# Transformer block joining latent attention and gated linear attention

A Trainium2 kernel in Tile, and a series of changes to it. Each change is traced through the code, then its result is given.

The kernel handles the 1024 tokens in two halves of 512; each half runs a gated-linear-attention phase over four heads, a latent-attention phase over eight heads, and a final gated projection with normalization. Weights other than `wgate` stream through the rotating pools `wraw`, `whi` and `wlo`; each is split into a rounded high part and a remainder, and `mm3` adds three TensorE products per pair into PSUM. ScalarE does the activations and high-part copies, VectorE and GpSimd the remainders and elementwise work, and DMAs issued from `nc.sync` and `nc.gpsimd` move data, including spills to DRAM tiles such as `ugd`, `vsp` and `ksp`. Phase pools open and close on stacks, so their SBUF and PSUM space is used again by the next phase. The scheduler derives all semaphores from tile accesses, and a slot passes to a new tile only after every access of the earlier one.

## The inputs

The reference program's inputs, by name, type and shape:

~~~text
x: float32 [1, 1024, 1024]
positions: int32 [1, 1024]
g_in: float32 [1, 1024]
w_in: float32 [1, 1024, 6320]
g_q: float32 [1, 384]
w_uq: float32 [1, 384, 768]
g_kv: float32 [1, 256]
w_ukv: float32 [1, 256, 1024]
w_gla_gate: float32 [1, 16, 512]
b_gla_gate: float32 [1, 512]
g_gla: float32 [1, 256]
w_proj_mla: float32 [1, 512, 1024]
w_proj_gla: float32 [1, 1024, 1024]
w_out: float32 [1, 1024, 1024]
g_final: float32 [1024]
~~~

## The kernel

This version passes the check below.

~~~python
from contextlib import ExitStack
import concourse.bass as bass
import concourse.tile as tile
from concourse import mybir
from concourse._compat import with_exitstack
F32 = mybir.dt.float32
F32R = mybir.dt.float32r
BF16 = mybir.dt.bfloat16
I32 = mybir.dt.int32
AF = mybir.ActivationFunctionType
ALU = mybir.AluOpType
PSUM = bass.MemoryType.PSUM
DRAM = bass.MemoryType.DRAM
P = 128
D = 1024
T = 1024
TH = 512
KT = 8
EPS = 1e-6
HEADS = 8
SCALE = 96 ** -0.5
DKS = 128 ** -0.5
NEG = -1e30
V_GIN, V_GQ, V_GKV, V_GGLA, V_B, V_FREQ, V_SGN = 0, 8, 11, 13, 15, 19, 20
NVEC = 22
U_MISC, U_Q, U_K, U_ZG, U_CQ, U_CKV, U_ZM, U_GM, U_GG = 0, 1, 5, 9, 17, 20, 22, 26, 34
NUNIT = 42
INV2PI = 0.15915494309189535
MAGIC = 12582912.0
C1 = 6.28125
C2 = 0.0019350051879882812
C3 = 3.0199159819e-07
PI_CLAMP = 3.1415925
HALF_PI = 1.5707963267948966
@with_exitstack
def hybrid_mla_gla_block_kernel(ctx: ExitStack, tc: tile.TileContext, x, xt, pos, vec, gfin, wf, wv, wgate,
                                wuqr, wqk, wuv, wpm, wpg, wo, idn_d, msk_d, rst_d, onh_d, spread_d, out):
    nc = tc.nc
    R = lambda ap: ap.bitcast(F32)
    def pool(name, bufs=1, space=None, stack=ctx, **kw):
        if space is not None:
            kw["space"] = space
        return stack.enter_context(tc.tile_pool(name=name, bufs=bufs, **kw))
    def mk(pl, shape, dt, tag, bufs=None):
        kw = {} if bufs is None else {"bufs": bufs}
        return pl.tile(shape, dt, tag=tag, name=tag, **kw)
    cst = pool("cst")
    wrp = pool("wraw", 3)
    whp = pool("whi", 3)
    wlp = pool("wlo", 2)
    xgp = pool("xg")
    up = pool("u")
    dram = pool("spill", 1, DRAM)
    pj = pool("pj", 3, PSUM)
    state = {"n": 0}
    def load_w(src, shape, lo_engine=None):
        n = shape[0] * shape[1] if len(shape) == 2 else shape[0] * shape[1] * shape[2]
        def view(t):
            f = t[:, 0:n]
            if len(shape) == 2:
                return f.rearrange("p (a b) -> p a b", a=shape[0])
            return f.rearrange("p (a b c) -> p a b c", a=shape[0], b=shape[1])
        raw = mk(wrp, [P, 1024], F32, "wraw")
        nc.sync.dma_start(out=view(raw), in_=src)
        hi = mk(whp, [P, 1024], F32R, "whi")
        nc.scalar.copy(out=hi[:, 0:n], in_=raw[:, 0:n])
        lo = mk(wlp, [P, 1024], F32R, "wlo")
        eng = lo_engine or nc.vector
        eng.tensor_tensor(out=lo[:, 0:n], in0=raw[:, 0:n], in1=R(hi[:, 0:n]), op=ALU.subtract)
        return view(hi), view(lo)
    def mm3(ps, pairs):
        n = len(pairs)
        for i, ((ah, al), (bh, bl)) in enumerate(pairs):
            nc.tensor.matmul(out=ps, lhsT=ah, rhs=bh, start=(i == 0), stop=False)
            nc.tensor.matmul(out=ps, lhsT=ah, rhs=bl, start=False, stop=False)
        for i, ((ah, al), (bh, bl)) in enumerate(pairs):
            nc.tensor.matmul(out=ps, lhsT=al, rhs=bh, start=False, stop=(i == n - 1))
    def split(hi, lo, src, lo_engine=None):
        nc.scalar.copy(out=hi, in_=src)
        (lo_engine or nc.vector).tensor_tensor(out=lo, in0=src, in1=R(hi), op=ALU.subtract)
    vecs = mk(cst, [P, NVEC], F32, "vecs")
    nc.sync.dma_start(out=vecs, in_=vec)
    def vcol(base, i=0):
        return vecs[:, base + i:base + i + 1]
    def load_xg(h):
        xh = mk(xgp, [P, KT, TH], F32R, "xh")
        xl = mk(xgp, [P, KT, TH], F32R, "xl")
        for kp in range(4):
            raw = mk(wrp, [P, 1024], F32, "wraw")
            rv = raw.rearrange("p (a b) -> p a b", a=2)
            nc.sync.dma_start(out=rv, in_=xt[h, kp])
            for a in range(2):
                kt = 2 * kp + a
                nc.scalar.activation(xh[:, kt, :], rv[:, a, :], AF.Copy, scale=vcol(V_GIN, kt))
                nc.vector.scalar_tensor_tensor(out=xl[:, kt, :], in0=rv[:, a, :], scalar=vcol(V_GIN, kt),
                                               in1=R(xh[:, kt, :]), op0=ALU.mult, op1=ALU.subtract)
        return xh, xl
    xg = {0: load_xg(0)}
    w_misc = {0: load_w(wf[U_MISC], (8, 128))}
    idn = mk(cst, [P, P], F32, "idn")
    nc.sync.dma_start(out=idn, in_=idn_d)
    idr = mk(cst, [P, P], F32R, "idr")
    nc.vector.tensor_copy(out=idr, in_=idn)
    gates_raw = mk(wrp, [P, 1024], F32, "wraw")
    nc.sync.dma_start(out=gates_raw[0:96, 0:512], in_=wgate)
    wgs = mk(cst, [P, 512], F32R, "wgs")
    nc.scalar.copy(out=wgs[0:96, :], in_=gates_raw[0:96, 0:512])
    nc.vector.tensor_tensor(out=wgs[64:96, :], in0=gates_raw[64:96, 0:512], in1=R(wgs[64:96, :]), op=ALU.subtract)
    rst = mk(cst, [P, TH], F32, "rst")
    nc.sync.dma_start(out=rst, in_=rst_d)
    msk = mk(cst, [P, 3, P], F32, "msk")
    nc.sync.dma_start(out=msk, in_=msk_d)
    onh_raw = mk(wrp, [P, 1024], F32, "wraw")
    nc.sync.dma_start(out=onh_raw[:, 0:256], in_=onh_d)
    onh = mk(cst, [P, 256], F32R, "onh")
    nc.vector.tensor_copy(out=onh, in_=onh_raw[:, 0:256])
    spr_raw = mk(wrp, [P, 1024], F32, "wraw")
    nc.sync.dma_start(out=spr_raw[0:16, 0:512], in_=spread_d)
    spr = mk(cst, [16, 4, P], F32R, "spr")
    nc.vector.tensor_copy(out=spr, in_=spr_raw[0:16, 0:512].rearrange("p (a b) -> p a b", a=4))
    onec = mk(cst, [P, 1], F32, "onec")
    nc.vector.memset(onec, 1.0)
    one2 = mk(cst, [P, 2], F32, "one2")
    nc.vector.memset(one2, 1.0)
    hpi = mk(cst, [P, 1], F32, "hpi")
    nc.vector.memset(hpi, HALF_PI)
    mhalf = mk(cst, [P, 8], F32, "mhalf")
    nc.vector.memset(mhalf, -0.5)
    ggh = mk(cst, [P, 2], F32, "ggh")
    nc.vector.tensor_scalar(out=ggh, in0=vecs[:, V_GGLA:V_GGLA + 2], scalar1=0.5, scalar2=None, op0=ALU.mult)
    junk = mk(cst, [P, D], BF16, "junk")
    gst = [mk(cst, [P, 256], F32, f"gst{g}") for g in range(4)]
    ugd = dram.tile([8, P, TH], F32, tag="ugd", name="ugd")
    vsp = dram.tile([P, 4, HEADS, P], F32R, tag="vsp", name="vsp")
    ksp = dram.tile([HEADS, 64, 2, TH], F32R, tag="ksp", name="ksp")
    def rsqrt_cols(dst, ssq, inv_n):
        n = ssq.shape[-1]
        ms = mk(up, [P, n], F32, f"ms{n}", bufs=2)
        nc.vector.tensor_scalar(out=ms, in0=ssq, scalar1=inv_n, scalar2=EPS, op0=ALU.mult, op1=ALU.add)
        nc.gpsimd.tensor_tensor(out=dst, in0=ms, in1=mhalf[:, 0:n], op=ALU.pow)
    def bcast_row(cols, dst):
        ps = mk(pj, [P, TH], F32, "pj")
        for t in range(4):
            nc.tensor.matmul(out=ps[:, t * P:(t + 1) * P], lhsT=cols[:, t:t + 1].broadcast_to([P, P]), rhs=idn,
                             start=True, stop=True)
        nc.scalar.copy(out=dst, in_=ps)
    for h in range(2):
        ssq = mk(up, [P, 4], F32, "ssq")
        for t in range(4):
            xr = mk(wrp, [P, 1024], F32, "wraw")
            nc.sync.dma_start(out=xr, in_=x[h, t])
            nc.scalar.activation(junk, xr, AF.Square, accum_out=ssq[:, t:t + 1])
        rcol = mk(up, [P, 4], F32, "rcol")
        rsqrt_cols(rcol, ssq, 1.0 / D)
        rbc = mk(up, [P, TH], F32, "rbc")
        bcast_row(rcol, rbc)
        xh, xl = xg.pop(h) if h in xg else load_xg(h)
        def proj(w, nk=KT):
            wh, wl = w
            ps = mk(pj, [P, TH], F32, "pj")
            mm3(ps, [((wh[:, k, :], wl[:, k, :]), (xh[:, k, :], xl[:, k, :])) for k in range(nk)])
            return ps
        def silu2(ps, dst, tmp_pool):
            zr = mk(tmp_pool, [P, TH], F32, "zr")
            nc.vector.tensor_tensor(out=zr, in0=ps, in1=rbc, op=ALU.mult)
            th = mk(tmp_pool, [P, TH], F32, "th")
            nc.scalar.activation(th, zr, AF.Tanh, scale=0.5)
            nc.vector.scalar_tensor_tensor(out=dst, in0=th, scalar=onec, in1=zr, op0=ALU.add, op1=ALU.mult)
        krr = mk(up, [P, TH], F32, "krr")
        with ExitStack() as gs:
            gp = pool("gla", 1, stack=gs)
            gp2 = pool("gla2", 2, stack=gs)
            gps = pool("glaps", 1, PSUM, stack=gs)
            ps = proj(w_misc.pop(h) if h in w_misc else load_w(wf[U_MISC], (8, 128)))
            al = mk(gp, [P, TH], F32, "al")
            nc.vector.tensor_tensor(out=al[0:96], in0=ps[0:96], in1=rbc[0:96], op=ALU.mult)
            nc.vector.tensor_tensor(out=krr[96:128], in0=ps[96:128], in1=rbc[96:128], op=ALU.mult)
            stk = mk(gp, [P, TH], F32R, "stk")
            nc.scalar.copy(out=stk[0:96], in_=al[0:96])
            nc.vector.tensor_tensor(out=stk[32:64], in0=al[32:64], in1=R(stk[32:64]), op=ALU.subtract)
            S = []
            for g in range(4):
                gx = mk(pj, [P, TH], F32, "pj")
                nc.tensor.matmul(out=gx, lhsT=wgs[0:96, g * P:(g + 1) * P], rhs=stk[0:96, :], start=True, stop=True)
                ab = mk(gp, [P, TH], F32, "ab")
                nc.scalar.activation(ab, gx, AF.Abs, bias=vcol(V_B, g))
                nc.scalar.activation(ab, ab, AF.Exp, scale=-1.0)
                nc.scalar.activation(ab, ab, AF.Ln, bias=onec)
                mn = mk(gp, [P, TH], F32, "mn")
                nc.vector.tensor_scalar(out=mn, in0=gx, scalar1=vcol(V_B, g), scalar2=0.0, op0=ALU.add, op1=ALU.min)
                nc.gpsimd.tensor_tensor(out=mn, in0=ab, in1=mn, op=ALU.subtract)
                s = mk(gp, [P, 4, P], F32, f"S{g}")
                nc.vector.tensor_tensor_scan(out=s.rearrange("p a b -> p (a b)"), data0=rst, data1=mn, initial=0.0,
                                             op0=ALU.mult, op1=ALU.add)
                S.append(s)
            for g in range(4):
                s = S[g]
                rel = mk(gp, [P, 4, P], F32, "rel")
                nc.vector.tensor_tensor(out=rel, in0=s, in1=s[:, :, 63:64].broadcast_to([P, 4, P]), op=ALU.subtract)
                relf = rel.rearrange("p a b -> p (a b)")
                dex = mk(gp2, [P, 5, 1], F32, "dex")
                nc.vector.tensor_copy(out=dex[:, 0:1, :], in_=s[:, 0:1, 63:64])
                nc.vector.tensor_tensor(out=dex[:, 1:4, :], in0=rel[:, 0:3, 127:128], in1=s[:, 1:4, 63:64], op=ALU.add)
                nc.vector.tensor_copy(out=dex[:, 4:5, :], in_=rel[:, 3:4, 127:128])
                dec = mk(gp2, [P, 5], F32, "dec")
                nc.scalar.activation(dec, dex.rearrange("p a b -> p (a b)"), AF.Exp, scale=-1.0 / 16)
                ep = mk(gp, [P, TH], F32, "ep")
                nc.scalar.activation(ep, relf, AF.Exp, scale=-1.0 / 16)
                en = mk(gp, [P, TH], F32, "en")
                nc.scalar.activation(en, relf, AF.Exp, scale=1.0 / 16)
                nc.gpsimd.tensor_tensor(out=ep, in0=ep, in1=rbc, op=ALU.mult)
                nc.gpsimd.tensor_tensor(out=en, in0=en, in1=rbc, op=ALU.mult)
                ps = proj(load_w(wf[U_Q + g], (8, 128)))
                qi = mk(gp, [P, TH], F32, "qi")
                nc.vector.scalar_tensor_tensor(out=qi, in0=ps, scalar=DKS, in1=ep, op0=ALU.mult, op1=ALU.mult)
                qh = mk(gp2, [P, TH], F32R, "qh")
                ql = mk(gp2, [P, TH], F32R, "ql")
                split(qh, ql, qi, nc.gpsimd)
                ps = proj(load_w(wf[U_K + g], (8, 128)))
                ki = mk(gp, [P, TH], F32, "ki")
                nc.vector.tensor_tensor(out=ki, in0=ps, in1=en, op=ALU.mult)
                kh = mk(gp2, [P, TH], F32R, "kh")
                kl = mk(gp2, [P, TH], F32R, "kl")
                split(kh, kl, ki, nc.gpsimd)
                va = load_w(wv[g, 0], (4, 256))
                vb = load_w(wv[g, 1], (4, 256))
                vh = mk(gp2, [P, 4, 256], F32R, "vh")
                vl = mk(gp2, [P, 4, 256], F32R, "vl")
                for tp in range(2):
                    ps = mk(pj, [P, 2, 256], F32, "pj")
                    for a in range(2):
                        t = 2 * tp + a
                        ts_ = slice(t * P, (t + 1) * P)
                        prs = [((xh[:, k, ts_], xl[:, k, ts_]), ((va if k < 4 else vb)[0][:, k % 4, :],
                                                                 (va if k < 4 else vb)[1][:, k % 4, :]))
                               for k in range(KT)]
                        mm3(ps[:, a, :], prs)
                    for a in range(2):
                        t = 2 * tp + a
                        nc.scalar.activation(vh[:, t, :], ps[:, a, :], AF.Copy, scale=rcol[:, t:t + 1])
                        nc.vector.scalar_tensor_tensor(out=vl[:, t, :], in0=ps[:, a, :], scalar=rcol[:, t:t + 1],
                                                       in1=R(vh[:, t, :]), op0=ALU.mult, op1=ALU.subtract)
                tp_ = mk(gps, [P, TH], F32, "tr")
                for c in range(4):
                    cs = slice(c * P, (c + 1) * P)
                    nc.tensor.transpose(out=tp_[:, cs], in_=ki[:, cs], identity=idn)
                kth = mk(gp, [P, TH], F32R, "kth")
                ktl = mk(gp, [P, TH], F32R, "ktl")
                split(kth, ktl, tp_)
                aps = mk(gps, [P, 4, P], F32, "at")
                for c in range(4):
                    cs = slice(c * P, (c + 1) * P)
                    mm3(aps[:, c, :], [((kh[:, cs], kl[:, cs]), (qh[:, cs], ql[:, cs]))])
                at = mk(gp, [P, 4, P], F32, "at")
                nc.vector.tensor_tensor(out=at, in0=aps, in1=msk[:, 0:1, :].broadcast_to([P, 4, P]), op=ALU.mult)
                ath = mk(gp, [P, 4, P], F32R, "ath")
                atl = mk(gp, [P, 4, P], F32R, "atl")
                split(ath, atl, at, nc.gpsimd)
                st, sh, sl = None, None, None
                if h == 1:
                    st = mk(gp2, [P, 256], F32, "st")
                    nc.vector.tensor_scalar(out=st, in0=gst[g], scalar1=dec[:, 0:1], scalar2=None, op0=ALU.mult)
                    sh = mk(gp2, [P, 256], F32R, "sh")
                    sl = mk(gp2, [P, 256], F32R, "sl")
                    split(sh, sl, st)
                oraw = mk(gp2, [P, 4, 256], F32, "oraw")
                oss = mk(gp2, [P, 4], F32, "oss")
                for cp in range(2):
                    ups = mk(gps, [P, 2, 256], F32, "ups")
                    ops = mk(gps, [P, 2, 256], F32, "ops", bufs=2)
                    for a in range(2):
                        c = 2 * cp + a
                        cs = slice(c * P, (c + 1) * P)
                        if not (h == 1 and c == 3):
                            mm3(ups[:, a, :], [((kth[:, cs], ktl[:, cs]), (vh[:, c, :], vl[:, c, :]))])
                        prs = [((ath[:, c, :], atl[:, c, :]), (vh[:, c, :], vl[:, c, :]))]
                        if sh is not None:
                            prs.append(((qh[:, cs], ql[:, cs]), (sh, sl)))
                        mm3(ops[:, a, :], prs)
                        nc.scalar.copy(out=oraw[:, c, :], in_=ops[:, a, :])
                        nc.scalar.activation(junk[:, 0:256], oraw[:, c, :], AF.Square, accum_out=oss[:, c:c + 1])
                        if h == 1 and c == 3:
                            continue
                        sm = mk(gp2, [P, 256], F32, "sm")
                        if st is None:
                            nc.vector.tensor_copy(out=sm, in_=ups[:, a, :])
                        else:
                            nc.vector.tensor_tensor(out=sm, in0=ups[:, a, :], in1=st, op=ALU.add)
                        if c == 3:
                            nc.vector.tensor_scalar(out=gst[g], in0=sm, scalar1=dec[:, 4:5], scalar2=None, op0=ALU.mult)
                        else:
                            st = mk(gp2, [P, 256], F32, "st")
                            nc.vector.tensor_scalar(out=st, in0=sm, scalar1=dec[:, c + 1:c + 2], scalar2=None,
                                                    op0=ALU.mult)
                            sh = mk(gp2, [P, 256], F32R, "sh")
                            sl = mk(gp2, [P, 256], F32R, "sl")
                            split(sh, sl, st)
                orn = mk(gp2, [P, 4], F32, "orn")
                rsqrt_cols(orn, oss, 1.0 / 256)
                for c in range(4):
                    nc.gpsimd.tensor_scalar(out=oraw[:, c, :], in0=oraw[:, c, :], scalar1=orn[:, c:c + 1], scalar2=None,
                                            op0=ALU.mult)
                for vt in range(2):
                    f = 2 * g + vt
                    zps = proj(load_w(wf[U_ZG + f], (8, 128)))
                    sz = mk(gp, [P, TH], F32, "sz")
                    silu2(zps, sz, gp)
                    otp = mk(gps, [P, TH], F32, "tr")
                    for c in range(4):
                        nc.tensor.transpose(out=otp[:, c * P:(c + 1) * P], in_=oraw[:, c, vt * P:(vt + 1) * P],
                                            identity=idn)
                    uo = mk(gp2, [P, TH], F32, "uo")
                    nc.vector.scalar_tensor_tensor(out=uo, in0=otp, scalar=ggh[:, vt:vt + 1], in1=sz,
                                                   op0=ALU.mult, op1=ALU.mult)
                    nc.sync.dma_start(out=ugd[f], in_=uo)
        um = mk(up, [P, 4, TH], F32, "um")
        with ExitStack() as as_:
            ap = pool("att", 1, stack=as_)
            aps_ = pool("attps", 1, PSUM, stack=as_)
            nk = 4 * (h + 1)
            ps_ = as_.enter_context(ExitStack())
            pp = pool("pre", 1, stack=ps_)
            pi = mk(pp, [P, TH], I32, "pi")
            nc.sync.dma_start(out=pi, in_=pos[:, h * TH:(h + 1) * TH].broadcast_to([P, TH]))
            ang = mk(pp, [P, TH], F32, "ang")
            nc.vector.tensor_copy(out=ang, in_=pi)
            nc.vector.tensor_scalar(out=ang, in0=ang, scalar1=vcol(V_FREQ), scalar2=None, op0=ALU.mult)
            tn = mk(pp, [P, TH], F32, "tn")
            nc.vector.tensor_scalar(out=tn, in0=ang, scalar1=INV2PI, scalar2=MAGIC, op0=ALU.mult, op1=ALU.add)
            nc.vector.tensor_scalar(out=tn, in0=tn, scalar1=MAGIC, scalar2=None, op0=ALU.subtract)
            for c in (C1, C2, C3):
                nc.vector.scalar_tensor_tensor(out=ang, in0=tn, scalar=-c, in1=ang, op0=ALU.mult, op1=ALU.add)
            nc.vector.tensor_scalar(out=ang, in0=ang, scalar1=PI_CLAMP, scalar2=-PI_CLAMP, op0=ALU.min, op1=ALU.max)
            nc.vector.scalar_tensor_tensor(out=tn, in0=ang, scalar=-1.0, in1=ang, op0=ALU.mult, op1=ALU.max)
            sn = mk(pp, [P, TH], F32, "sn")
            nc.scalar.activation(sn, ang, AF.Sin, scale=vcol(V_SGN))
            cn = mk(pp, [P, TH], F32, "cn")
            nc.scalar.activation(cn, tn, AF.Sin, scale=-1.0, bias=hpi)
            def latent(u0, n, gbase, width, tag):
                raws = mk(pp, [P, 3, TH], F32, "craw")
                sq = mk(pp, [P, TH], F32, "csq")
                for i in range(n):
                    ps = proj(load_w(wf[u0 + i], (8, 128)))
                    nc.vector.tensor_copy(out=raws[:, i, :], in_=ps)
                    if i == 0:
                        nc.scalar.activation(sq, raws[:, i, :], AF.Square)
                    else:
                        s2 = mk(pp, [P, TH], F32, "csq2")
                        nc.scalar.activation(s2, raws[:, i, :], AF.Square)
                        nc.gpsimd.tensor_tensor(out=sq, in0=sq, in1=s2, op=ALU.add)
                cps = mk(pj, [P, TH], F32, "pj")
                for t in range(4):
                    nc.tensor.matmul(out=cps[:, 2 * t:2 * t + 2], lhsT=sq[:, t * P:(t + 1) * P], rhs=one2,
                                     start=True, stop=True)
                f1 = mk(pp, [P, 4], F32, "f1")
                nc.vector.tensor_tensor(out=f1, in0=rcol, in1=rcol, op=ALU.mult)
                f2 = mk(pp, [P, 4], F32, "f2")
                nc.vector.tensor_tensor(out=f2.unsqueeze(2), in0=cps[:, 0:8].rearrange("p (a b) -> p a b", b=2)[:, :, 0:1],
                                        in1=f1.unsqueeze(2), op=ALU.mult)
                f3 = mk(pp, [P, 4], F32, "f3")
                rsqrt_cols(f3, f2, 1.0 / width)
                nc.vector.tensor_tensor(out=f3, in0=f3, in1=rcol, op=ALU.mult)
                fb = mk(pp, [P, TH], F32, "fb")
                bcast_row(f3, fb)
                hi = mk(ap, [P, n, TH], F32R, "chi" + tag)
                lo = mk(ap, [P, n, TH], F32R, "clo" + tag)
                for i in range(n):
                    nc.vector.scalar_tensor_tensor(out=raws[:, i, :], in0=raws[:, i, :], scalar=vcol(gbase, i), in1=fb,
                                                   op0=ALU.mult, op1=ALU.mult)
                    split(hi[:, i, :], lo[:, i, :], raws[:, i, :], nc.gpsimd)
                return hi, lo
            kvh, kvl = latent(U_CKV, 2, V_GKV, 256, "k")
            qqh, qql = latent(U_CQ, 3, V_GQ, 384, "q")
            def rotate(raw, rows):
                sw = mk(pp, [P, TH], F32, "sw")
                nc.vector.stream_shuffle(out=sw[rows], in_=raw[rows], mask=[(i + 16) % 32 for i in range(32)])
                nc.gpsimd.tensor_tensor(out=sw[rows], in0=sw[rows], in1=sn[rows], op=ALU.mult)
                nc.vector.tensor_tensor(out=raw[rows], in0=raw[rows], in1=cn[rows], op=ALU.mult)
                nc.vector.tensor_tensor(out=raw[rows], in0=raw[rows], in1=sw[rows], op=ALU.add)
            kb = [mk(ap, [P, 2, T], F32R, f"kb{i}") for i in range(2)]
            rotate(krr, slice(96, 128))
            krs = mk(pp, [P, 2, TH], F32R, "krs")
            split(krs[96:128, 0, :], krs[96:128, 1, :], krr[96:128])
            tks = slice(h * TH, (h + 1) * TH)
            for i in range(2):
                nc.scalar.copy(out=kb[i][64:96, :, tks], in_=R(krs[96:128]))
                if h == 1:
                    nc.gpsimd.dma_start(out=kb[i][64:96, :, 0:TH], in_=krsp)
                nc.vector.tensor_copy(out=kb[i][96:98, 0, 0:nk * P], in_=onec[96:98].broadcast_to([2, nk * P]))
            if h == 0:
                krsp = dram.tile([32, 2, TH], F32R, tag="krsp", name="krsp")
                nc.gpsimd.dma_start(out=krsp, in_=krs[96:128])
            w = load_w(wuqr, (2, 3, 128))
            qr = mk(ap, [P, 2, 2, TH], F32R, "qr")
            for j in range(2):
                ps = mk(pj, [P, TH], F32, "pj")
                mm3(ps, [((w[0][:, j, k, :], w[1][:, j, k, :]), (qqh[:, k, :], qql[:, k, :])) for k in range(3)])
                qrr = mk(pp, [P, TH], F32, "qrr")
                nc.scalar.copy(out=qrr, in_=ps)
                rotate(qrr, slice(0, P))
                split(qr[:, j, 0, :], qr[:, j, 1, :], qrr)
            vm = mk(ap, [P, 4, HEADS, P], F32R, "vm")
            w = load_w(wuv, (2, 512))
            for t in range(4):
                ts_ = slice(t * P, (t + 1) * P)
                ps = mk(pj, [P, TH], F32, "pj")
                mm3(ps, [((kvh[:, k, ts_], kvl[:, k, ts_]), (w[0][:, k, :], w[1][:, k, :])) for k in range(2)])
                pv = ps.rearrange("p (a b) -> p a b", a=HEADS)
                nc.scalar.copy(out=vm[:, t, :, 0:64], in_=pv)
                nc.vector.tensor_tensor(out=vm[:, t, :, 64:128], in0=pv, in1=R(vm[:, t, :, 0:64]), op=ALU.subtract)
            if h == 0:
                nc.gpsimd.dma_start(out=vsp, in_=vm)
            ps_.close()
            lp = pool("loop", 1, stack=as_)
            ap2 = pool("att2", 2, stack=as_)
            ap3 = pool("att3", 3, stack=as_)
            rs = mk(aps_, [P, TH], F32, "rs")
            for j in range(4):
                w = load_w(wqk[j], (5, 128))
                qps = mk(pj, [P, TH], F32, "pj")
                mm3(qps, [((w[0][:, k, :], w[1][:, k, :]), (qqh[:, k, :], qql[:, k, :])) for k in range(3)])
                kps = mk(pj, [P, TH], F32, "pj")
                mm3(kps, [((w[0][:, 3 + k, :], w[1][:, 3 + k, :]), (kvh[:, k, :], kvl[:, k, :])) for k in range(2)])
                if h == 1:
                    vo = mk(ap2, [P, 4, 2, P], F32R, "vo")
                    nc.gpsimd.dma_start(out=vo, in_=vsp[:, :, 2 * j:2 * j + 2, :])
                for e in range(2):
                    hd = 2 * j + e
                    es = slice(64 * e, 64 * e + 64)
                    kk = kb[e]
                    nc.scalar.copy(out=kk[0:64, 0, tks], in_=kps[es])
                    nc.vector.tensor_tensor(out=kk[0:64, 1, tks], in0=kps[es], in1=R(kk[0:64, 0, tks]), op=ALU.subtract)
                    if h == 0:
                        nc.gpsimd.dma_start(out=ksp[hd], in_=kk[0:64, :, 0:TH])
                    else:
                        nc.gpsimd.dma_start(out=kk[0:64, :, 0:TH], in_=ksp[hd])
                    qt = mk(ap2, [P, 2, TH], F32R, "qt")
                    nc.scalar.copy(out=qt[0:64, 0, :], in_=qps[es])
                    nc.vector.tensor_tensor(out=qt[0:64, 1, :], in0=qps[es], in1=R(qt[0:64, 0, :]), op=ALU.subtract)
                    rr = slice(32 * (hd % 4), 32 * (hd % 4) + 32)
                    nc.gpsimd.tensor_copy(out=qt[64:96], in_=R(qr[rr, hd // 4]))
                    mx = mk(ap2, [P, 4, 2], F32, "mx")
                    for t in range(4):
                        parts = []
                        if h == 1:
                            parts.append((0, TH))
                        parts.append((h * TH, (t + 1) * P))
                        for b, (k0, n) in enumerate(parts):
                            ps = mk(aps_, [P, TH], F32, "sc", bufs=3)
                            nc.tensor.matmul(out=ps[:, 0:n], lhsT=qt[0:96, 0, t * P:(t + 1) * P],
                                             rhs=kk[0:96, 0, k0:k0 + n], start=True, stop=True)
                            if b == len(parts) - 1:
                                nc.vector.tensor_tensor(out=ps[:, n - P:n], in0=ps[:, n - P:n], in1=msk[:, 1, :],
                                                        op=ALU.add)
                            nc.vector.reduce_max(mx[:, t, b:b + 1], ps[:, 0:n], axis=mybir.AxisListType.X)
                    if h == 1:
                        m1 = mk(ap2, [P, 4, 1], F32, "m1")
                        nc.vector.tensor_tensor(out=m1, in0=mx[:, :, 0:1], in1=mx[:, :, 1:2], op=ALU.max)
                    else:
                        m1 = mx[:, :, 0:1]
                    mt = mk(ap2, [P, 4, 2], F32R, "mt")
                    nc.vector.tensor_scalar(out=mt[:, :, 0:1], in0=m1, scalar1=-1.0, scalar2=None, op0=ALU.mult)
                    nc.vector.scalar_tensor_tensor(out=mt[:, :, 1:2], in0=m1, scalar=-1.0, in1=R(mt[:, :, 0:1]),
                                                   op0=ALU.mult, op1=ALU.subtract)
                    ps = mk(aps_, [P, TH], F32, "sc", bufs=3)
                    for t in range(4):
                        nc.tensor.matmul(out=ps[0:2, t * P:(t + 1) * P], lhsT=mt[:, t, :], rhs=idr, start=True, stop=True)
                    nc.scalar.copy(out=qt[96:98, 0, :], in_=ps[0:2])
                    ov = mk(aps_, [P, TH], F32, "ov")
                    acc = mk(ap2, [P, TH], F32, "acc")
                    for kt in range(nk):
                        q0 = max(kt - 4 * h, 0) * P
                        n = TH - q0
                        ks = slice(kt * P, (kt + 1) * P)
                        ps = mk(aps_, [P, TH], F32, "sc", bufs=3)
                        nc.tensor.matmul(out=ps[:, 0:n], lhsT=kk[0:98, 0, ks], rhs=qt[0:98, 0, q0:TH], start=True, stop=False)
                        nc.tensor.matmul(out=ps[:, 0:n], lhsT=kk[0:96, 0, ks], rhs=qt[0:96, 1, q0:TH], start=False, stop=False)
                        nc.tensor.matmul(out=ps[:, 0:n], lhsT=kk[0:96, 1, ks], rhs=qt[0:96, 0, q0:TH], start=False, stop=True)
                        if kt >= 4 * h:
                            nc.vector.tensor_tensor(out=ps[:, 0:P], in0=ps[:, 0:P], in1=msk[:, 2, :], op=ALU.add)
                        p = acc if kt == 0 else mk(ap3, [P, TH], F32, "p")
                        nc.scalar.activation(p[:, 0:n], ps[:, 0:n], AF.Exp, scale=SCALE)
                        ph = mk(ap3, [P, TH], F32R, "ph")
                        pl = mk(ap3, [P, TH], F32R, "pl")
                        nc.scalar.copy(out=ph[:, 0:n], in_=p[:, 0:n])
                        nc.vector.tensor_tensor(out=pl[:, 0:n], in0=p[:, 0:n], in1=R(ph[:, 0:n]), op=ALU.subtract)
                        if kt > 0:
                            nc.gpsimd.tensor_tensor(out=acc[:, q0:TH], in0=acc[:, q0:TH], in1=p[:, 0:n], op=ALU.add)
                        vv = vm[:, kt - 4 * h, hd, :] if kt >= 4 * h else vo[:, kt, e, :]
                        nc.tensor.matmul(out=ov[:, q0:TH], lhsT=vv, rhs=ph[:, 0:n], start=(kt == 0), stop=False)
                        nc.tensor.matmul(out=ov[:, q0:TH], lhsT=vv, rhs=pl[:, 0:n], start=False, stop=(kt == nk - 1))
                    ah = mk(lp, [P, 2, TH], F32R, "ah")
                    split(ah[:, 0, :], ah[:, 1, :], acc)
                    oh = onh[:, 126 - 2 * hd:254 - 2 * hd]
                    nc.tensor.matmul(out=rs, lhsT=oh, rhs=ah[:, 0, :], start=(hd == 0), stop=False)
                    nc.tensor.matmul(out=rs, lhsT=oh, rhs=ah[:, 1, :], start=False, stop=(hd == 7))
                    ot = mk(lp, [64, TH], F32, "ot")
                    nc.scalar.copy(out=ot, in_=ov[64:128])
                    nc.vector.tensor_tensor(out=um[es, j, :], in0=ov[0:64], in1=ot, op=ALU.add)
                zps = proj(load_w(wf[U_ZM + j], (8, 128)))
                sz = mk(lp, [P, TH], F32, "sz")
                silu2(zps, sz, lp)
                nc.gpsimd.tensor_tensor(out=um[:, j, :], in0=um[:, j, :], in1=sz, op=ALU.mult)
            ri = mk(lp, [64, TH], F32, "ot")[0:16]
            nc.vector.reciprocal(out=ri, in_=rs[0:16])
            rih = mk(lp, [P, 2, TH], F32R, "ah")[0:16]
            split(rih[:, 0, :], rih[:, 1, :], ri)
            for j in range(4):
                ps = mk(pj, [P, TH], F32, "pj")
                nc.tensor.matmul(out=ps, lhsT=spr[:, j, :], rhs=rih[:, 0, :], start=True, stop=False)
                nc.tensor.matmul(out=ps, lhsT=spr[:, j, :], rhs=rih[:, 1, :], start=False, stop=True)
                nc.vector.tensor_tensor(out=um[:, j, :], in0=um[:, j, :], in1=ps, op=ALU.mult)
        with ExitStack() as fs:
            fp = pool("fin", 1, stack=fs)
            fp2 = pool("fin2", 2, stack=fs)
            fps = pool("finps", 5, PSUM, stack=fs)
            gh = mk(fp, [P, 8, TH], F32R, "gh")
            gl = mk(fp, [P, 8, TH], F32R, "gl")
            mhh = mk(fp, [P, 4, TH], F32R, "mhh")
            mll = mk(fp, [P, 4, TH], F32R, "mll")
            for f in range(8):
                ur = mk(fp2, [P, TH], F32, "ur")
                nc.sync.dma_start(out=ur, in_=ugd[f])
                split(gh[:, f, :], gl[:, f, :], ur, nc.gpsimd)
            for f in range(4):
                split(mhh[:, f, :], mll[:, f, :], um[:, f, :])
            zh = mk(fp, [P, 8, TH], F32R, "zh")
            zl = mk(fp, [P, 8, TH], F32R, "zl")
            wm = None
            for j in range(8):
                th = []
                for u in (U_GM, U_GG):
                    ps = proj(load_w(wf[u + j], (8, 128)))
                    t1 = mk(fp, [P, TH], F32, "t1")
                    nc.vector.tensor_tensor(out=t1, in0=ps, in1=rbc, op=ALU.mult)
                    t2 = mk(fp2, [P, TH], F32, "t2")
                    nc.scalar.activation(t2, t1, AF.Tanh, scale=0.5)
                    th.append(t2)
                if j % 2 == 0:
                    wm = load_w(wpm[j // 2], (2, 4, 128))
                y1 = mk(fps, [P, TH], F32, "y")
                mm3(y1, [((wm[0][:, j % 2, k, :], wm[1][:, j % 2, k, :]), (mhh[:, k, :], mll[:, k, :])) for k in range(4)])
                nc.vector.scalar_tensor_tensor(out=th[0], in0=th[0], scalar=onec, in1=y1, op0=ALU.add, op1=ALU.mult)
                wg = load_w(wpg[j], (8, 128))
                y2 = mk(fps, [P, TH], F32, "y")
                mm3(y2, [((wg[0][:, k, :], wg[1][:, k, :]), (gh[:, k, :], gl[:, k, :])) for k in range(8)])
                nc.vector.scalar_tensor_tensor(out=th[1], in0=th[1], scalar=onec, in1=y2, op0=ALU.add, op1=ALU.mult)
                nc.gpsimd.tensor_tensor(out=th[0], in0=th[0], in1=th[1], op=ALU.add)
                split(zh[:, j, :], zl[:, j, :], th[0], nc.gpsimd)
            gf = mk(fp, [P, D], F32, "gf")
            nc.sync.dma_start(out=gf, in_=gfin.broadcast_to([P, D]))
            xo = [mk(fp, [P, D], F32, f"xo{t}") for t in range(4)]
            for t in range(4):
                nc.sync.dma_start(out=xo[t], in_=x[h, t])
            for n in range(2):
                ns = slice(n * TH, (n + 1) * TH)
                ps = [mk(fps, [P, TH], F32, "y") for _ in range(4)]
                for kp in range(4):
                    w = load_w(wo[n, kp], (2, 512))
                    for t in range(4):
                        ts_ = slice(t * P, (t + 1) * P)
                        for i in range(2):
                            k = 2 * kp + i
                            nc.tensor.matmul(out=ps[t], lhsT=zh[:, k, ts_], rhs=w[0][:, i, :], start=(k == 0), stop=False)
                            nc.tensor.matmul(out=ps[t], lhsT=zh[:, k, ts_], rhs=w[1][:, i, :], start=False, stop=False)
                            nc.tensor.matmul(out=ps[t], lhsT=zl[:, k, ts_], rhs=w[0][:, i, :], start=False, stop=(k == 7))
                for t in range(4):
                    nc.vector.scalar_tensor_tensor(out=xo[t][:, ns], in0=ps[t], scalar=0.5, in1=xo[t][:, ns],
                                                   op0=ALU.mult, op1=ALU.add)
            for t in range(4):
                fsq = mk(fp2, [P, 1], F32, "fsq")
                nc.scalar.activation(junk, xo[t], AF.Square, accum_out=fsq)
                fr = mk(fp2, [P, 1], F32, "fr")
                rsqrt_cols(fr, fsq, 1.0 / D)
                nc.vector.scalar_tensor_tensor(out=xo[t], in0=xo[t], scalar=fr, in1=gf, op0=ALU.mult, op1=ALU.mult)
                nc.sync.dma_start(out=out[h, t], in_=xo[t])
_OUTS = [((1, T, D), "float32")]
_FREQ = [1.0, 0.5623413324356079, 0.3162277638912201, 0.17782793939113617, 0.10000000149011612, 0.05623413249850273,
         0.03162277489900589, 0.017782794311642647, 0.009999999776482582, 0.005623413249850273, 0.003162277629598975,
         0.0017782794311642647, 0.0010000000474974513, 0.000562341301701963, 0.0003162277571391314,
         0.00017782794020604342]
def _layout(x, positions, g_in, w_in, g_q, w_uq, g_kv, w_ukv, w_gla_gate, b_gla_gate, g_gla, w_proj_mla, w_proj_gla,
            w_out, g_final):
    import numpy as np
    a = [np.asarray(v) for v in (x, positions, g_in, w_in, g_q, w_uq, g_kv, w_ukv, w_gla_gate, b_gla_gate, g_gla,
                                 w_proj_mla, w_proj_gla, w_out, g_final)]
    (x, positions, g_in, w_in, g_q, w_uq, g_kv, w_ukv, w_gate, b_gate, g_gla, w_pm, w_pg, w_out, g_final) = a
    f = np.float32
    w = w_in[0]
    def tiles(m, nk):
        return m.reshape(nk, 128, -1, 128).transpose(2, 1, 0, 3)
    misc = np.zeros((D, 128), w.dtype)
    for o in (0, 32, 64):
        misc[:, o:o + 16] = w[:, 3232:3248]
    misc[:, 96:128] = w[:, 640:672]
    wf = np.concatenate([tiles(misc, 8), tiles(w[:, 1184:1696], 8), tiles(w[:, 1696:2208], 8), tiles(w[:, 3248:4272], 8),
                         tiles(w[:, 0:384], 8), tiles(w[:, 384:640], 8), tiles(w[:, 672:1184], 8),
                         tiles(w[:, 4272:5296], 8), tiles(w[:, 5296:6320], 8)])
    wv = w[:, 2208:3232].reshape(2, 4, 128, 4, 256).transpose(3, 0, 2, 1, 4)
    uq = w_uq[0].reshape(384, HEADS, 96)
    uqn = tiles(uq[:, :, 0:64].reshape(384, 512), 3)
    uqr = tiles(uq[:, :, 64:96].reshape(384, 256), 3).transpose(1, 0, 2, 3)
    ukv = w_ukv[0].reshape(256, HEADS, 128)
    ukn = tiles(ukv[:, :, 0:64].reshape(256, 512), 2)
    wqk = np.concatenate([uqn, ukn], axis=2)
    wuv = ukv[:, :, 64:128].reshape(2, 128, 512).transpose(1, 0, 2)
    wpm = tiles(w_pm[0], 4).reshape(4, 2, 128, 4, 128).transpose(0, 2, 1, 3, 4)
    wpg = tiles(w_pg[0], 8)
    wo = w_out[0].reshape(4, 2, 128, 2, 512).transpose(3, 0, 2, 1, 4)
    wg = np.zeros((96, 512), w_gate.dtype)
    for o in (0, 32, 64):
        wg[o:o + 16] = w_gate[0]
    vec = np.zeros((128, NVEC), f)
    vec[:, V_GIN:V_GIN + 8] = g_in[0].reshape(8, 128).T
    vec[:, V_GQ:V_GQ + 3] = g_q[0].reshape(3, 128).T
    vec[:, V_GKV:V_GKV + 2] = g_kv[0].reshape(2, 128).T
    vec[:, V_GGLA:V_GGLA + 2] = g_gla[0].reshape(2, 128).T
    vec[:, V_B:V_B + 4] = b_gate[0].reshape(4, 128).T
    vec[:, V_FREQ] = np.tile(np.array(_FREQ, f), 8)
    vec[:, V_SGN] = np.where(np.arange(128) % 32 < 16, -1.0, 1.0)
    xt = x[0].T.reshape(4, 2, 128, 2, TH).transpose(3, 0, 2, 1, 4)
    i = np.arange(128)
    msk = np.zeros((128, 3, 128), f)
    msk[:, 0] = i[None, :] >= i[:, None]
    msk[:, 1] = np.where(i[None, :] <= i[:, None], 0.0, NEG)
    msk[:, 2] = np.where(i[:, None] <= i[None, :], 0.0, NEG)
    rst = np.ones((128, TH), f)
    rst[:, ::128] = 0.0
    onh = np.zeros((128, 256), f)
    onh[:, 126:128] = 1.0
    spr = np.zeros((16, 4, 128), f)
    for j in range(4):
        spr[4 * j, j, 0:64] = 0.5
        spr[4 * j + 2, j, 64:128] = 0.5
    arrays = [x[0].reshape(2, 4, 128, D), xt, positions.reshape(1, T), vec, g_final.reshape(1, D), wf, wv, wg, uqr, wqk,
              wuv, wpm, wpg, wo, np.eye(128, dtype=f), msk, rst, onh, spr.reshape(16, 512)]
    return [np.ascontiguousarray(v) for v in arrays]
def _build(arrays):
    import concourse.bacc as _bacc
    nc = _bacc.Bacc("TRN2", target_bir_lowering=False, num_devices=1)
    args = []
    for n, a in enumerate(arrays):
        args.append(nc.dram_tensor(f"in_{n}_dram", a.shape, mybir.dt.from_np(a.dtype), kind="ExternalInput").ap())
    o = nc.dram_tensor("out_0_dram", (1, T, D), F32, kind="ExternalOutput").ap()
    args.append(o.rearrange("o (h t p) d -> (o h) t p d", h=2, t=4))
    with tile.TileContext(nc) as tc:
        hybrid_mla_gla_block_kernel(tc, *args)
    return nc
def kernel(**inputs):
    from concourse.bass_utils import run_bass_kernel_spmd as _run
    arrays = _layout(**inputs)
    nc = _build(arrays)
    r = _run(nc, [{f"in_{n}_dram": a for n, a in enumerate(arrays)}], core_ids=[0])
    return r.results[0]["out_0_dram"]
~~~

## The check

Each version is built for the chip and then run in the instruction-level simulator with its race detector on. The run must end, and the outputs must be finite and agree with the reference within bounds. A version can fail by a data race (a PSUM bank conflict among them), a semaphore race, a deadlock, NaN or inf, wrong values, a read of memory that it has not written, or a refusal by the build. The simulator fills memory that was never written with NaN and refuses most reads of bytes that still belong to an earlier tile. Tile gives a tile its slot at its first write; tiles of one tag take their slots in the order in which the code first writes them, while other ready work may be reordered; a deadlock over slots is found when the kernel is built.

## Change 1, to the kernel above

~~~diff
--- before.py
+++ after.py
@@ -172,7 +172,7 @@
             gp2 = pool("gla2", 2, stack=gs)
             gps = pool("glaps", 1, PSUM, stack=gs)
             ps = proj(w_misc.pop(h) if h in w_misc else load_w(wf[U_MISC], (8, 128)))
-            al = mk(gp, [P, TH], F32, "al")
+            al = mk(gp2, [P, TH], F32, "al")
             nc.vector.tensor_tensor(out=al[0:96], in0=ps[0:96], in1=rbc[0:96], op=ALU.mult)
             nc.vector.tensor_tensor(out=krr[96:128], in0=ps[96:128], in1=rbc[96:128], op=ALU.mult)
             stk = mk(gp, [P, TH], F32R, "stk")
@@ -182,11 +182,11 @@
             for g in range(4):
                 gx = mk(pj, [P, TH], F32, "pj")
                 nc.tensor.matmul(out=gx, lhsT=wgs[0:96, g * P:(g + 1) * P], rhs=stk[0:96, :], start=True, stop=True)
-                ab = mk(gp, [P, TH], F32, "ab")
+                ab = mk(gp2, [P, TH], F32, "ab")
                 nc.scalar.activation(ab, gx, AF.Abs, bias=vcol(V_B, g))
                 nc.scalar.activation(ab, ab, AF.Exp, scale=-1.0)
                 nc.scalar.activation(ab, ab, AF.Ln, bias=onec)
-                mn = mk(gp, [P, TH], F32, "mn")
+                mn = mk(gp2, [P, TH], F32, "mn")
                 nc.vector.tensor_scalar(out=mn, in0=gx, scalar1=vcol(V_B, g), scalar2=0.0, op0=ALU.add, op1=ALU.min)
                 nc.gpsimd.tensor_tensor(out=mn, in0=ab, in1=mn, op=ALU.subtract)
                 s = mk(gp, [P, 4, P], F32, f"S{g}")
@@ -195,7 +195,7 @@
                 S.append(s)
             for g in range(4):
                 s = S[g]
-                rel = mk(gp, [P, 4, P], F32, "rel")
+                rel = mk(gp2, [P, 4, P], F32, "rel")
                 nc.vector.tensor_tensor(out=rel, in0=s, in1=s[:, :, 63:64].broadcast_to([P, 4, P]), op=ALU.subtract)
                 relf = rel.rearrange("p a b -> p (a b)")
                 dex = mk(gp2, [P, 5, 1], F32, "dex")
@@ -217,7 +217,7 @@
                 ql = mk(gp2, [P, TH], F32R, "ql")
                 split(qh, ql, qi, nc.gpsimd)
                 ps = proj(load_w(wf[U_K + g], (8, 128)))
-                ki = mk(gp, [P, TH], F32, "ki")
+                ki = mk(gp2, [P, TH], F32, "ki")
                 nc.vector.tensor_tensor(out=ki, in0=ps, in1=en, op=ALU.mult)
                 kh = mk(gp2, [P, TH], F32R, "kh")
                 kl = mk(gp2, [P, TH], F32R, "kl")
~~~

The change moves the tiles `al`, `ab`, `mn`, `rel` and `ki` from the one-buffer pool `gla` to the two-buffer pool `gla2`. Two things are to be checked: whether `gla` and `gla2` together with the outer pools fit in a partition of SBUF, and whether each reused slot of `ki` is rewritten only after the splits and transposes of its earlier tile have read it.

Each of the five tiles is 128 by 512 in F32, 2 KiB per partition. `gla` falls from 42 KiB to 32; `gla2`, where a tag has two slots, rises from 52.25 to 72.25. The outer pools hold `cst` 15.75, `wraw` 12, `whi` 12, `wlo` 8, `xg` 32 and `up` 12.19, which is 91.94. The sum is 196.19 of about 208 KiB usable. Both pools close with `gs` before `att` or `fin` opens, so the later phases keep their peaks of 202.13 and 202.06.

`ki` is written by VectorE and read six times: by the ScalarE copy and the GpSimd subtract of `split(kh, kl, ki, nc.gpsimd)`, and by four `nc.tensor.transpose` calls. The tile of `g = 2` reuses a slot that `g = 0` or `g = 1` held. That slot is released only after all six reads, so the VectorE write waits for three engines. The reads need `kh`, `kl` and the `tr` bank, whose earlier users precede them in the code, so no wait leads back to the new `ki`. `ab` is released by the `mn` subtract, `mn` by the scan, `rel` by the `dex`, `ep` and `en` reads.

Verdict: it passes the check.

Result: the version passed the check.

## Change 2, to the kernel above

This one passes the check and is taken as given; a later change starts from it.

~~~diff
--- before.py
+++ after.py
@@ -40,6 +40,7 @@
     def pool(name, bufs=1, space=None, stack=ctx, **kw):
         if space is not None:
             kw["space"] = space
+        kw["reuse_waits"] = "tile"
         return stack.enter_context(tc.tile_pool(name=name, bufs=bufs, **kw))
     def mk(pl, shape, dt, tag, bufs=None):
         kw = {} if bufs is None else {"bufs": bufs}
@@ -131,6 +132,7 @@
     junk = mk(cst, [P, D], BF16, "junk")
     gst = [mk(cst, [P, 256], F32, f"gst{g}") for g in range(4)]
     ugd = dram.tile([8, P, TH], F32, tag="ugd", name="ugd")
+    gtd = dram.tile([16, P, TH], F32, tag="gtd", name="gtd")
     vsp = dram.tile([P, 4, HEADS, P], F32R, tag="vsp", name="vsp")
     ksp = dram.tile([HEADS, 64, 2, TH], F32R, tag="ksp", name="ksp")
     def rsqrt_cols(dst, ssq, inv_n):
@@ -166,6 +168,13 @@
             th = mk(tmp_pool, [P, TH], F32, "th")
             nc.scalar.activation(th, zr, AF.Tanh, scale=0.5)
             nc.vector.scalar_tensor_tensor(out=dst, in0=th, scalar=onec, in1=zr, op0=ALU.add, op1=ALU.mult)
+        def gate(i, tmp_pool):
+            ps = proj(load_w(wf[U_GM + i], (8, 128)))
+            zr = mk(tmp_pool, [P, TH], F32, "zr")
+            nc.vector.tensor_tensor(out=zr, in0=ps, in1=rbc, op=ALU.mult)
+            th = mk(tmp_pool, [P, TH], F32, "th")
+            nc.scalar.activation(th, zr, AF.Tanh, scale=0.5)
+            nc.sync.dma_start(out=gtd[i], in_=th)
         krr = mk(up, [P, TH], F32, "krr")
         with ExitStack() as gs:
             gp = pool("gla", 1, stack=gs)
@@ -497,6 +506,8 @@
                     ot = mk(lp, [64, TH], F32, "ot")
                     nc.scalar.copy(out=ot, in_=ov[64:128])
                     nc.vector.tensor_tensor(out=um[es, j, :], in0=ov[0:64], in1=ot, op=ALU.add)
+                    gate(2 * hd, lp)
+                    gate(2 * hd + 1, lp)
                 zps = proj(load_w(wf[U_ZM + j], (8, 128)))
                 sz = mk(lp, [P, TH], F32, "sz")
                 silu2(zps, sz, lp)
@@ -529,12 +540,9 @@
             wm = None
             for j in range(8):
                 th = []
-                for u in (U_GM, U_GG):
-                    ps = proj(load_w(wf[u + j], (8, 128)))
-                    t1 = mk(fp, [P, TH], F32, "t1")
-                    nc.vector.tensor_tensor(out=t1, in0=ps, in1=rbc, op=ALU.mult)
-                    t2 = mk(fp2, [P, TH], F32, "t2")
-                    nc.scalar.activation(t2, t1, AF.Tanh, scale=0.5)
+                for i in (j, 8 + j):
+                    t2 = mk(fp2, [P, TH], F32, "t2", bufs=4)
+                    nc.sync.dma_start(out=t2, in_=gtd[i])
                     th.append(t2)
                 if j % 2 == 0:
                     wm = load_w(wpm[j // 2], (2, 4, 128))
@@ -643,7 +651,7 @@
         args.append(nc.dram_tensor(f"in_{n}_dram", a.shape, mybir.dt.from_np(a.dtype), kind="ExternalInput").ap())
     o = nc.dram_tensor("out_0_dram", (1, T, D), F32, kind="ExternalOutput").ap()
     args.append(o.rearrange("o (h t p) d -> (o h) t p d", h=2, t=4))
-    with tile.TileContext(nc) as tc:
+    with tile.TileContext(nc, schedule_with_timeline_sim=True) as tc:
         hybrid_mla_gla_block_kernel(tc, *args)
     return nc
 def kernel(**inputs):
~~~

## Change 3, on top of change 2

~~~diff
--- before.py
+++ after.py
@@ -540,9 +540,12 @@
             wm = None
             for j in range(8):
                 th = []
-                for i in (j, 8 + j):
-                    t2 = mk(fp2, [P, TH], F32, "t2", bufs=4)
-                    nc.sync.dma_start(out=t2, in_=gtd[i])
+                for u in (U_GM, U_GG):
+                    ps = proj(load_w(wf[u + j], (8, 128)))
+                    t1 = mk(fp, [P, TH], F32, "t1")
+                    nc.vector.tensor_tensor(out=t1, in0=ps, in1=rbc, op=ALU.mult)
+                    t2 = mk(fp2, [P, TH], F32, "t2")
+                    nc.scalar.activation(t2, t1, AF.Tanh, scale=0.5)
                     th.append(t2)
                 if j % 2 == 0:
                     wm = load_w(wpm[j // 2], (2, 4, 128))
~~~

The change makes the final phase compute the gates again with `proj` and `Tanh` instead of loading them from `gtd`, while the `gate` calls remain. Two things are to be checked: whether `wm` keeps its `whi` and `wlo` slots through the odd `j` while the other weight loads still obtain theirs, and whether the stores to `gtd` stay ordered across both halves with no load following.

Weight tiles are first written in the order `U_GM`, `U_GG`, `wm`, `wg` for an even `j`, then `U_GM`, `U_GG`, `wg` for the odd one. `wm` keeps one of three `whi` slots and one of two `wlo` slots until the odd `y1`. One `wlo` slot remains, and the even `wg`, the odd `U_GM` and the odd `U_GG` use it in turn, each freeing it when its own `mm3` ends. First writes keep code order, so the odd `U_GM` cannot take it before `wg`. The odd `y1` needs `wm`, `mhh`, `mll` and one of five `y` banks, none behind a later load, so `wm` is released and the odd `wg` follows. With `t1` at 2 KiB and `t2` at 4, the phase takes 202.06 of about 208 KiB.

The gates store rows 0 to 15 once in each half. `gtd` is one tracked tile, so the second half's store of a row waits for the first half's store to complete. Each store holds its `th` slot until it has read it, so the next writer of those bytes comes after. The outputs use the new `t2` values and no row of `gtd`.

Verdict: it passes the check.

Result: the version passed the check.

## Change 4, to the kernel above

~~~diff
--- before.py
+++ after.py
@@ -166,13 +166,14 @@
             th = mk(tmp_pool, [P, TH], F32, "th")
             nc.scalar.activation(th, zr, AF.Tanh, scale=0.5)
             nc.vector.scalar_tensor_tensor(out=dst, in0=th, scalar=onec, in1=zr, op0=ALU.add, op1=ALU.mult)
+        ug = mk(up, [P, 8, TH], F32, "ug")
         krr = mk(up, [P, TH], F32, "krr")
         with ExitStack() as gs:
             gp = pool("gla", 1, stack=gs)
             gp2 = pool("gla2", 2, stack=gs)
             gps = pool("glaps", 1, PSUM, stack=gs)
             ps = proj(w_misc.pop(h) if h in w_misc else load_w(wf[U_MISC], (8, 128)))
-            al = mk(gp, [P, TH], F32, "al")
+            al = mk(gp2, [P, TH], F32, "al")
             nc.vector.tensor_tensor(out=al[0:96], in0=ps[0:96], in1=rbc[0:96], op=ALU.mult)
             nc.vector.tensor_tensor(out=krr[96:128], in0=ps[96:128], in1=rbc[96:128], op=ALU.mult)
             stk = mk(gp, [P, TH], F32R, "stk")
@@ -182,7 +183,7 @@
             for g in range(4):
                 gx = mk(pj, [P, TH], F32, "pj")
                 nc.tensor.matmul(out=gx, lhsT=wgs[0:96, g * P:(g + 1) * P], rhs=stk[0:96, :], start=True, stop=True)
-                ab = mk(gp, [P, TH], F32, "ab")
+                ab = mk(gp2, [P, TH], F32, "ab")
                 nc.scalar.activation(ab, gx, AF.Abs, bias=vcol(V_B, g))
                 nc.scalar.activation(ab, ab, AF.Exp, scale=-1.0)
                 nc.scalar.activation(ab, ab, AF.Ln, bias=onec)
~~~

The change declares a tile `ug` of eight rows in `up`, with no access to it, and moves `al` and `ab` to the two-buffer pool `gla2`. Two things are to be checked: whether `up` with `ug` declared fits in SBUF beside the pools open in every phase, and whether each slot of `ab` is rewritten only after the `mn` subtraction has read its earlier tile.

`ug` is 128 by 8 by 512 in F32, 16 KiB per partition. A pool reserves room for each declared tag, so `up` grows from 12.19 KiB to 28.19. With `cst` 15.75, `wraw` 12, `whi` 12, `wlo` 8 and `xg` 32, the outer pools hold 107.94. The first phase adds `gla` 38 and `gla2` 60.25, making 206.19, inside the roughly 208 KiB that the Trainium skill calls usable under SBUF — State Buffer. In the first half's attention phase `att` takes 60, `loop` 12 and `att2` 12.13 (`qt` 8, `acc` 4, small tiles), making 192.06. Less than 16 KiB remains. `att3` holds `p`, `ph` and `pl`, three tags of three 2 KiB slots, so it needs 18 and finds no room.

`ab` has four tiles on two slots. The Abs of a later `g` writes a slot only after the earlier tile's release, which follows the GpSimd subtract into `mn`, so that place holds.

The final phase would need 107.94 + 102 + 8.13 KiB, also too much, but `att3` of the first half stands before it in the code.

Verdict: the build refuses it.

Result: the version was refused by the build.

~~~text
ValueError: Not enough space for pool "att3" with 18 kb per partition, max_allocated=0 in MemoryType.SB. There was 15.78125 kb per partition left
  Pool allocated at kernel.py:43
  line 653, in kernel: nc = _build(arrays)
  line 648, in _build: hybrid_mla_gla_block_kernel(tc, *args)
~~~
